# A change to a kernel

A Trainium2 kernel in Tile for eight cores. Each change is traced through the code before it is run; then its result is given, and at the end why.

## The inputs

From the reference program:

~~~python
D_MODEL = 1024
BATCH = 1
SEQ = 512
DEPTH = 2
CHUNK = 64
Q_BLOCK = 128
HEAD_DIM = 64
A_HEADS = 4
A_V_DIM = 2 * HEAD_DIM
B_HEADS = 8
B_KV_HEADS = 2
B_GROUP = B_HEADS // B_KV_HEADS
WINDOW = 128
W_CHUNKS = WINDOW // CHUNK
BAND = (W_CHUNKS + 1) * CHUNK
C_HEADS = 8
IDX_HEADS = 4
IDX_DIM = 32
TOPK_MAX = 256
NUM_BUCKETS = 32
MAX_DISTANCE = 1024
REL_HEADS = A_HEADS + B_HEADS + C_HEADS
N_BRANCH = 3
BRANCH_WIDTH = 512
N_GROUPS = 4
EXPERTS_PER_GROUP = 4
N_EXPERTS = N_GROUPS * EXPERTS_PER_GROUP
TOP_E = 2
EXPERT_FF = 256
EPS = 1e-6
NEG = -1e30
COL_SIZES = (A_HEADS * 2 * HEAD_DIM, A_HEADS * 2 * HEAD_DIM, A_HEADS * A_V_DIM,
             B_HEADS * HEAD_DIM, B_KV_HEADS * HEAD_DIM, B_KV_HEADS * HEAD_DIM,
             C_HEADS * HEAD_DIM, HEAD_DIM, HEAD_DIM,
             IDX_HEADS * IDX_DIM, IDX_DIM, IDX_HEADS)
IN_COLS = sum(COL_SIZES)
kernel_name = 'hybrid_chunk_causal_block'
_drawn_inputs = setup_float32
def setup_float32(seed: int = 0) -> dict:
    key = jax.random.key(0)
    ks = jax.random.split(key, 20)
    def nrm(k, shape, scale):
        return jax.random.normal(k, shape, jnp.float32) * scale
    return {
        'x': nrm(ks[0], (BATCH, SEQ, D_MODEL), 1.0),
        'rel_bias': nrm(ks[1], (NUM_BUCKETS, REL_HEADS), 0.5),
        'norm_mix_g': 1.0 + nrm(ks[2], (DEPTH, D_MODEL), 0.05),
        'w_in': nrm(ks[3], (DEPTH, D_MODEL, IN_COLS), D_MODEL ** -0.5),
        'qk_norm_g': 1.0 + nrm(ks[4], (DEPTH, N_BRANCH, 2, HEAD_DIM), 0.05),
        'diff_lambda': nrm(ks[5], (DEPTH, 4, HEAD_DIM), 0.1),
        'diff_subln_g': 1.0 + nrm(ks[6], (DEPTH, A_V_DIM), 0.05),
        'sinks': nrm(ks[7], (DEPTH, B_HEADS), 0.5),
        'w_branch': nrm(ks[8], (DEPTH, N_BRANCH, BRANCH_WIDTH, D_MODEL), BRANCH_WIDTH ** -0.5),
        'w_gate': nrm(ks[9], (DEPTH, D_MODEL, N_BRANCH * D_MODEL), D_MODEL ** -0.5),
        'b_gate': nrm(ks[10], (DEPTH, N_BRANCH * D_MODEL), 0.02),
        'w_out': nrm(ks[11], (DEPTH, D_MODEL, D_MODEL), D_MODEL ** -0.5),
        'norm_ffn_g': 1.0 + nrm(ks[12], (DEPTH, D_MODEL), 0.05),
        'w_router_group': nrm(ks[13], (DEPTH, D_MODEL, N_GROUPS), D_MODEL ** -0.5),
        'b_router_group': nrm(ks[14], (DEPTH, N_GROUPS), 0.01),
        'w_router_expert': nrm(ks[15], (DEPTH, D_MODEL, N_EXPERTS), D_MODEL ** -0.5),
        'b_router_expert': nrm(ks[16], (DEPTH, N_EXPERTS), 0.01),
        'w_ff_gate': nrm(ks[17], (DEPTH, N_EXPERTS, D_MODEL, EXPERT_FF), D_MODEL ** -0.5),
        'w_ff_up': nrm(ks[18], (DEPTH, N_EXPERTS, D_MODEL, EXPERT_FF), D_MODEL ** -0.5),
        'w_ff_down': nrm(ks[19], (DEPTH, N_EXPERTS, EXPERT_FF, D_MODEL), EXPERT_FF ** -0.5),
    }
def setup_float32(seed=0):
    import zlib
    import numpy as np
    out = dict(_drawn_inputs(seed))
    spreads = {}
    factors = {'sinks': 8.0, 'b_gate': 2.763, 'b_router_group': 3.116, 'b_router_expert': 3.148}
    for name, (base, spread) in spreads.items():
        noise = np.random.default_rng([zlib.crc32(name.encode()), seed]).standard_normal(out[name].shape)
        drawn = base * np.exp(spread * noise) if base else spread * noise
        out[name] = __import__('jax').numpy.asarray(drawn.astype(out[name].dtype))
    for name, factor in factors.items():
        out[name] = (out[name] * factor).astype(out[name].dtype)
    return out
def setup_inputs():
    return {k: jnp.asarray(v).astype(jnp.bfloat16) for k, v in setup_float32(0).items()}
~~~

## The kernel

This version passes the check below. Parts that the changes do not touch are left out, as marked.

~~~python
import math
import ml_dtypes
import numpy as np
import concourse.bass as bass
from concourse import mybir
A = mybir.ActivationFunctionType
O = mybir.AluOpType
X = mybir.AxisListType.X
F32 = mybir.dt.float32
F16 = mybir.dt.float16
BF = mybir.dt.bfloat16
G8 = [list(range(8))]
EPS = 1e-6
NEG = -1e30
AX8 = ("core_a", "core_b", "hbm")
def input_shard_spec():
    return {
        "x": (None, AX8, None),
        "w_branch": (None, None, None, AX8),
        "w_ff_gate": (None, AX8, None, None),
        "w_ff_up": (None, AX8, None, None),
        "w_ff_down": (None, AX8, None, None),
    }
def _bucket(rel):
    n = np.abs(rel)
    nf = np.maximum(n, 1).astype(np.float32)
    large = 8 + (np.log(nf / np.float32(8)).astype(np.float32) / np.float32(math.log(1024 / 8)) * np.float32(8)).astype(np.int32)
    large = np.minimum(large, 15)
    return np.where(rel > 0, 16, 0) + np.where(n < 8, n, large)
# ... lines 30 to 42 left out
    cb = np.concatenate([i128, np.full((128, 128), 1 / 1024), bd, rev, dup, np.full((128, 128), 1 / 128)], 1).astype(bf)
# ... lines 44 to 60 left out
def kernel(tc, ins, outs):
    nc = tc.nc
    from contextlib import ExitStack
    with ExitStack() as es:
        _body(tc, nc, ins, outs, es)
def _body(tc, nc, ins, outs, es):
    from contextlib import contextmanager
    ET = mybir.EngineType
# ... lines 69 to 76 left out
    tab = nc.dram_tensor("k_tab", [20, 1024], BF)
# ... lines 78 to 82 left out
    def ps(shape, dt=F32, tag="ps"):
        per = 2048 // (2 if dt in (F16, BF) else 4)
        t = pp.tile([128, per], dt, name=tag, tag=tag, bufs=4)
        n = 1
        for s in shape[1:]:
            n *= s
        v = t[0:shape[0], 0:n]
        if len(shape) == 3:
            v = v.rearrange("p (a b) -> p a b", a=shape[1])
        return v
    mm = nc.tensor.matmul
    V = nc.vector
    S = nc.scalar
    Pl = nc.gpsimd
    SP = nc.sync
    LNSET = "natural_log_exp_and_others"
    EXSET = "exp_and_others"
    def after(dma, ins_):
        tc.add_manual_dep(
            dma.ins, ins_.ins.name,
            mybir.DependencyInfo(mybir.DependencyClass.Sync, mybir.DependencyReason.DATA), reason="load order",
        )
    TAGS = {
# ... lines 106 to 111 left out
    def T(shape, dt, name, bufs=1):
        tag, bufs = TAGS.get(name, (name, bufs))
        return ap_.tile(shape, dt, name=name, tag=tag, bufs=bufs)
# ... lines 115 to 117 left out
    prm = cp.tile([16, 128], BF, name="prm")
    SP.dma_start(out=prm[:], in_=ins["norm_mix_g"][:, :].rearrange("l (k p) -> (l k) p", p=128))
    cb = cp.tile([128, 896], BF, name="cb")
    SP.dma_start(out=cb[:, 0:256], in_=cbd[:, 0:256])
    ident = cb[:, 0:128]
# ... lines 123 to 126 left out
    o128 = cb[:, 768:896]
    prm2 = cp.tile([32, 128], BF, name="prm2")
    qkr = ins["qk_norm_g"][:, :, :, :].rearrange("l b t d -> (l b t) d")
    W = [{}, {}]
    def load_s2(l):
        W[l]["s2"] = wp.tile([128, 8, 292], BF, name="ws2", tag="ws2")
        wi = ins["w_in"][l].rearrange("(k p) c -> p k c", p=128)
        return SP.dma_start(out=W[l]["s2"][:], in_=wi[:, :, 2816:3108])
    def load_s1(l):
        W[l]["s1"] = wp.tile([128, 8, 256], BF, name="ws1", tag="ws1")
        wi = ins["w_in"][l].rearrange("(k p) c -> p k c", p=128)
        return SP.dma_start(out=W[l]["s1"][:], in_=wi[:, :, 2048:2304])
    def load_kv(l, half, i0=0, i1=4):
        if half == 0 and i0 == 0:
            W[l]["kv"] = wp.tile([128, 8, 1024], BF, name="wkv", tag="w16")
        wi = ins["w_in"][l].rearrange("(k p) c -> p k c", p=128)
        first = None
        for i in range(i0, i1):
            d = SP.dma_start(
                out=W[l]["kv"][:, 2 * i:2 * i + 2, half * 512:half * 512 + 512],
                in_=wi[:, 2 * i:2 * i + 2, 512 + half * 512:1024 + half * 512],
            )
            first = first or d
        return first
    def load_q(l):
        W[l]["q"] = wp.tile([128, 8, 512], BF, name="wq", tag="wq")
        wi = ins["w_in"][l].rearrange("(k p) c -> p k c", p=128)
        for i in range(4):
            SP.dma_start(out=W[l]["q"][:, 2 * i:2 * i + 2, :], in_=wi[:, 2 * i:2 * i + 2, 0:512])
    def load_qt(l):
        W[l]["qt"] = wp.tile([128, 8, 128], BF, name="wqt", tag="wqt")
        return SP.dma_start(
            out=W[l]["qt"][:],
            in_=ins["w_in"][l, :, bass.ds(pid * 128 + (pid // 4) * 256 + 1536, 128)].rearrange("(k p) c -> p k c", p=128),
        )
    def load_g(l, n):
        w = W[l]
        if n == 0:
            w["g"] = wp.tile([128, 8, 3, 128], BF, name="wg", tag="wg")
        return SP.dma_start(
            out=w["g"][:, :, n, :],
            in_=ins["w_gate"][l, :, bass.ds(pid * 128 + n * 1024, 128)].rearrange("(k p) c -> p k c", p=128),
        )
    def load_b(l):
        w = W[l]
        w["b"] = wp.tile([128, 12, 128], BF, name="wb", tag="wb")
        first = None
        for n in range(3):
            d = SP.dma_start(out=w["b"][:, 4 * n:4 * n + 4, :], in_=ins["w_branch"][l, n].rearrange("(t p) c -> p t c", p=128))
            first = first or d
        return first
    def load_gb(l):
        first = load_g(l, 0)
        load_g(l, 1)
        load_g(l, 2)
        load_b(l)
        return first
    def load_o(l, i0=0, i1=8):
        if i0 == 0:
            W[l]["o"] = wp.tile([128, 8, 1024], BF, name="wo", tag="wo")
        first = None
        for i in range(i0, i1):
            d = SP.dma_start(out=W[l]["o"][:, i, :], in_=ins["w_out"][l, i * 128:(i + 1) * 128, :])
            first = first or d
        return first
    def load_ffe(l, e):
        w = W[l]
        if e == 0:
            w["fg"] = wp.tile([128, 2, 8, 256], BF, name="wfg", tag="wfg", bufs=1)
            w["fu"] = wp.tile([128, 2, 8, 256], BF, name="wfu", tag="wfu", bufs=1)
# ... lines 197 to 205 left out
    def load_fd(l):
        w = W[l]
        w["fd"] = wp.tile([128, 4, 1024], BF, name="wfd", tag="wfd", bufs=1)
        first = None
        for e in range(2):
            for f in range(2):
                d = SP.dma_start(out=w["fd"][:, 2 * e + f, :], in_=ins["w_ff_down"][l, e, f * 128:(f + 1) * 128, :])
                first = first or d
        return first
    def load_ff(l):
        load_ffe(l, 0)
        load_ffe(l, 1)
        load_fd(l)
# ... lines 219 to 221 left out
    mkh = cp.tile([128, 256], BF, name="mkh")
    jd = cp.tile([128, 256], F32, name="jd")
    rb = cp.tile([32, 20], BF, name="rb")
    oh = T([32, 1024], BF, "oh")
    ch = cp.tile([128, 192], F16, name="ch")
    mka = cp.tile([128, 704], BF, name="mka")
# ... lines 228 to 230 left out
    snk = cp.tile([128, 2, 4], BF, name="snk")
    bgt = cp.tile([128, 2, 3], BF, name="bgt")
    wr = cp.tile([128, 2, 8, 20], BF, name="wr")
    rbias = cp.tile([64, 2, 20], BF, name="rbias")
    selt = cp.tile([16, 256], F16, name="selt")
# ... lines 236 to 249 left out
    def mid_constants():
        Pl.dma_start(out=mka[:], in_=mkd[bass.ds(pid, 1), 0:704].to_broadcast([128, 704]))
        Pl.dma_start(out=ch[:], in_=chd[:, :])
        Pl.dma_start(out=lpt[:], in_=ins["diff_lambda"][:, :, :].rearrange("l f d -> (l f d)").unsqueeze(0).to_broadcast([128, 512]))
        for a in range(2):
            Pl.dma_start(
                out=snk[a * 64:(a + 1) * 64],
                in_=ins["sinks"][:, a::2].unsqueeze(0).to_broadcast([64, 2, 4]),
            )
        for l in range(2):
            for n in range(3):
                Pl.dma_start(
                    out=bgt[:, l, n:n + 1],
                    in_=ins["b_gate"][l:l + 1, bass.ds(pid * 128 + n * 1024, 128)].rearrange("o p -> p o"),
                )
    def late_constants():
        SP.dma_start(out=selt[:], in_=seld[:, bass.ds(pid * 256, 256)])
        for l in range(2):
            SP.dma_start(out=wr[:, l, :, 0:4], in_=ins["w_router_group"][l].rearrange("(k p) c -> p k c", p=128))
            SP.dma_start(out=wr[:, l, :, 4:20], in_=ins["w_router_expert"][l].rearrange("(k p) c -> p k c", p=128))
            SP.dma_start(out=rbias[:, l, 0:4], in_=ins["b_router_group"][l:l + 1, :].to_broadcast([64, 4]))
            SP.dma_start(out=rbias[:, l, 4:20], in_=ins["b_router_expert"][l:l + 1, :].to_broadcast([64, 16]))
    epst = cp.tile([128, 1], F32, name="epst")
    V.memset(epst[:], EPS)
    qbd = cp.tile([128, 12, 128], F16, name="qbd")
    V.memset(qbd[:], 0.0)
    kall = cp.tile([128, 10, 7, 64], F16, name="kall")
    vball = cp.tile([64, 10, 256], F16, name="vball")
    V.memset(kall[:, 0:2], 0.0)
    V.memset(vball[:, 0:2], 0.0)
    gl16 = cp.tile([64, 16], F32, name="gl16")
    el16 = cp.tile([64, 16], F32, name="el16")
    rep1 = cp.tile([64, 8], F32, name="rep1")
    rep2 = cp.tile([64, 8], F32, name="rep2")
    for t in (gl16, el16, rep1, rep2):
        V.memset(t[:], NEG)
    xT = cp.tile([128, 8, 64], F32, name="xT")
    pt = ps([128, 8, 64], BF)
    for k in range(8):
        nc.tensor.transpose(pt[:, k, :], xin[:, k * 128:(k + 1) * 128], ident[0:64, 0:64])
    V.tensor_copy(xT[:], pt)
    pc = cp.tile([128, 48], F32, name="pc")
    pt2 = ps([128, 16], BF)
    nc.tensor.transpose(pt2, prm[:], ident[0:16, 0:16])
    V.tensor_copy(pc[:, 0:16], pt2)
    def gq(l, b, t):
        i = 34 + (l * 3 + b) * 2 + t
        return pc[:, i:i + 1]
    lam_init = [0.8 - 0.6 * math.exp(-0.3 * l) for l in range(2)]
    def gains_setup():
        pt3 = ps([128, 32], BF)
        nc.tensor.transpose(pt3, prm2[:], ident[0:32, 0:32])
        V.tensor_copy(pc[:, 16:48], pt3)
        V.tensor_scalar(pc[:, 46:48], pc[:, 46:48], 0.125, None, O.mult)
        pcq = pc[:, 34:46].rearrange("p (a t) -> p a t", t=2)
        V.tensor_scalar(pcq[:, :, 0], pcq[:, :, 0], 0.125, None, O.mult)
        for l in range(2):
            V.tensor_scalar(pc[:, 32 + l:33 + l], pc[:, 32 + l:33 + l], 1.0 - lam_init[l], None, O.mult)
    sA = cp.tile([128, 2], F32, name="sA")
    nsnk = cp.tile([128, 2, 4], F32, name="nsnk")
    hb = cp.tile([128, 2, 3], F32, name="hb")
    wrf = cp.tile([128, 2, 8, 20], F32, name="wrf")
    bA = cp.tile([128, 4, 512], BF, name="bA")
    bC = cp.tile([128, 4, 512], BF, name="bC")
    bB = cp.tile([128, 4, 192], BF, name="bB")
    def bias_table():
        tsb = T([20, 1024], BF, "tsb")
        for j in range(2):
            p = ps([20, 512])
            mm(p, rb[:], oh[:, j * 512:(j + 1) * 512], start=True, stop=True)
            S.activation(tsb[:, j * 512:(j + 1) * 512], p, A.Copy)
        return SP.dma_start(out=tab[:, :], in_=tsb[:])
    def win(h0, t0, hstep, n):
        base = tab[h0:h0 + 1, bass.ds(t0, 256)]
        return bass.AP(base.tensor, base.offset, [[1, 64], [hstep * 1024, 4], [1, n]])
    def load_bias(which):
        first = None
        for a in range(2):
            sl = slice(a * 64, (a + 1) * 64)
            if which == 0:
                d = SP.dma_start(out=bA[sl], in_=win(0, 448 - pid * 64, 1, 512))
            elif which == 1:
                d = SP.dma_start(out=bB[sl], in_=win(4 + a, 320, 2, 192))
            else:
                d = SP.dma_start(out=bC[sl], in_=win(12 + a, 448 - pid * 64, 2, 512))
            first = first or d
        return first
    lps = cp.tile([128, 2, 2], F32, name="lps")
    lpe = cp.tile([128, 2, 2], F32, name="lpe")
    def lam_sums():
        lpv = lpt[:].rearrange("p (l f t d) -> p l f t d", l=2, f=2, t=2)
        lpp = T([128, 4, 64], F32, "rl")
        V.tensor_tensor(lpp[:].rearrange("p (l f) d -> p l f d", l=2), lpv[:, :, :, 0, :], lpv[:, :, :, 1, :], O.mult)
        V.tensor_reduce(lps[:].rearrange("p l f -> p (l f)"), lpp[:], X, O.add)
    def lam_diff():
        V.memset(sA[:], 1.0)
        for l in range(2):
            V.tensor_tensor(sA[64:128, l:l + 1], lpe[64:128, l, 1:2], lpe[64:128, l, 0:1], O.subtract)
        for l in range(2):
            V.tensor_scalar(sA[64:128, l:l + 1], sA[64:128, l:l + 1], -lam_init[l], None, O.add)
        V.tensor_scalar(nsnk[:], snk[:], -1.0, None, O.mult)
    def rstd_of(out, p, scale=1.0):
        n = p.shape[0]
        S.activation(out, p, A.Ln, bias=epst[0:n], scale=scale)
        S.activation(out, out, A.Exp, scale=-0.5)
    class Norm:
        def __init__(self, gi, hname):
            self.gi = gi
            self.sq = T([128, 8, 64], BF, "sq")
            self.xg = T([128, 8, 64], F32, "xg")
            self.p = ps([128, 64])
            self.hname = hname
        def piece(self, a, b):
            S.activation(self.sq[:, a:b], xT[:, a:b], A.Square)
            for k in range(a, b):
                mm(self.p, o1024, self.sq[:, k, :], start=(k == 0), stop=(k == 7))
            V.tensor_tensor(
                self.xg[:, a:b], xT[:, a:b],
                pc[:, self.gi + a:self.gi + b].unsqueeze(2).to_broadcast([128, b - a, 64]), O.mult,
            )
        def finish(self):
            r = T([128, 64], F32, "nr")
            rstd_of(r[:], self.p)
            self.h = T([128, 8, 64], F16, self.hname)
            for a in (0, 4):
                self.last = V.tensor_tensor(
                    self.h[:, a:a + 4], self.xg[:, a:a + 4], r[:].unsqueeze(1).to_broadcast([128, 4, 64]), O.mult
                )
            return self.h
    @contextmanager
    def coll(sems, souts, stream=None):
        with tc.collective(replica_groups=G8, shared_outs=souts, sems=sems, stream=stream) as cc:
            yield cc
# ... lines 383 to 385 left out
    for l in range(2):
# ... lines 387 to 392 left out
        with coll(6, [kix[:], kall[:, 2:10], vball[:, 2:10], vall[:], hall[:], qrv[:]]) as cc:
# ... lines 394 to 400 left out
            kis = T([128, 64], F16, "kis")
            kis_i = S.activation(kis[:], kpi, A.Copy)
            i0 = cc.remote_dma_broadcast_einops(kix[:], kis[:], remote_sem=cc.sems[0], repeat="R p f -> S p R f")
            cc.wait_inc(cc.sems[0], i0, acquire=[kix[:]])
            def hall_send():
                i4 = cc.remote_dma_broadcast_einops(
                    hall[:].rearrange("p r t c -> p r (t c)"), h[:].rearrange("p t c -> p (t c)"),
                    remote_sem=cc.sems[4], repeat="R p f -> S p R f",
                )
                cc.wait_inc(cc.sems[4], i4, acquire=[hall[:]])
            hall_send()
            if l == 0:
                after(load_s1(0), kis_i)
                load_qt(0)
                mid_constants()
            qi = ps([128, 64])
            for k in range(8):
                mm(qi, w["s2"][:, k, 128:256], h[:, k, :], start=(k == 0), stop=(k == 7))
            qis = T([128, 64], F16, "qis")
            S.activation(qis[:], qi, A.Copy)
            wi_ = ps([128, 4])
            for a in range(2):
                for k in range(8):
                    mm(wi_[a * 64:(a + 1) * 64], h[:, k, :], w["s2"][:, k, 288:292], start=(k == 0), stop=(k == 7))
            wis = T([128, 4], F32, "wis")
            wis_i = V.tensor_copy(wis[:], wi_)
            if l == 0:
                gains_setup()
                bias_table()
                load_q(0)
                load_bias(0)
            def q_proj(b):
                p = ps([128, 4, 64])
                for t in range(4):
                    for k in range(8):
                        mm(p[:, t, :], w["q"][:, k, t * 128:(t + 1) * 128], h[:, k, :], start=(k == 0), stop=(k == 7))
                qsq = T([128, 4, 64], BF, "qsq", 2)
                S.activation(qsq[:], p, A.Square)
                return p, qsq
            def q_rstd(qsq):
                sp = ps([128, 4, 64])
                mm(sp, bd64, qsq[:], start=True, stop=True)
                qr = T([128, 4, 64], F32, "qr", 2)
                rstd_of(qr[:], sp)
                return qr
            def q_scale(b, p, qr, a):
                sl = slice(a * 64, (a + 1) * 64)
                V.scalar_tensor_tensor(
                    qbd[sl, b * 4:(b + 1) * 4, sl], p[sl], gq(l, b, 0)[sl], qr[sl], O.mult, O.mult
                )
            qtp = {}
            def qt_mm(k0, k1):
                if k0 == 0:
                    qtp[0] = ps([128, 512])
                for k in range(k0, k1):
                    mm(qtp[0], w["qt"][:, k, :], hall[:, :, k, :], start=(k == 0), stop=(k == 7))
            def qt_send():
                p = qtp[0]
                qsq = T([128, 512], BF, "qsqt")
                S.activation(qsq[:], p, A.Square)
                sp = ps([128, 512])
                mm(sp, bd64, qsq[:], start=True, stop=True)
                qr = T([128, 512], F32, "qrt")
                rstd_of(qr[:], sp)
                qs = T([128, 512], F16, "qst")
                gc = pc[:, 46 + l:47 + l]
                if l == 0:
                    V.scalar_tensor_tensor(qs[:], p, gc, qr[:], O.mult, O.mult)
                else:
                    S.activation(qs[:], p, A.Copy, scale=gc)
                    Pl.tensor_tensor(qs[:], qs[:], qr[:], O.mult)
                i5 = cc.remote_dma_broadcast_einops(
                    qrv[:], qs[:].rearrange("p (s c) -> p s c", s=8), remote_sem=cc.sems[5], rearrange="R p S c -> S p R c",
                )
                cc.wait_inc(cc.sems[5], i5, acquire=[qrv[:]])
            def qt_fill():
                for a in range(2):
                    sl = slice(a * 64, (a + 1) * 64)
                    Pl.tensor_copy(qbd[sl, 4:12, sl], qrv[sl])
            kp = ps([128, 7, 64])
            def k_projA():
                for t in range(4):
                    for k in range(8):
                        mm(kp[:, t, :], w["kv"][:, k, t * 128:(t + 1) * 128], h[:, k, :], start=(k == 0), stop=(k == 7))
            def k_projB():
                for t, src, c0 in ((6, w["s2"], 0), (4, w["s1"], 0), (5, w["s1"], 64)):
                    for a in range(2):
                        for k in range(8):
                            mm(
                                kp[a * 64:(a + 1) * 64, t, :], src[:, k, c0:c0 + 64], h[:, k, :],
                                start=(k == 0), stop=(k == 7), tile_position=(0, a * 64),
                            )
                ksq = T([128, 7, 64], BF, "ksq")
                S.activation(ksq[:], kp, A.Square)
                return ksq
            def k_rstd(ksq):
                ksp = ps([128, 7, 64])
                mm(ksp, bd64, ksq[:], start=True, stop=True)
                kr = T([128, 7, 64], F32, "kr")
                rstd_of(kr[:], ksp)
                return kr
            def k_send(kr):
                ks = T([128, 7, 64], F16, "ks")
                V.scalar_tensor_tensor(ks[:, 0:4], kp[:, 0:4], gq(l, 0, 1), kr[:, 0:4], O.mult, O.mult)
                V.scalar_tensor_tensor(ks[:, 4:6], kp[:, 4:6], gq(l, 1, 1), kr[:, 4:6], O.mult, O.mult)
                ki = V.scalar_tensor_tensor(ks[:, 6], kp[:, 6], gq(l, 2, 1), kr[:, 6], O.mult, O.mult)
                i1 = cc.remote_dma_broadcast_einops(
                    kall[:, 2:10].rearrange("p r t c -> p r (t c)"), ks[:].rearrange("p t c -> p (t c)"),
                    remote_sem=cc.sems[1], repeat="R p f -> S p R f",
                )
                cc.wait_inc(cc.sems[1], i1, acquire=[kall[:, 2:10]])
                return ki
            vs = T([64, 640], F16, "vs")
            vbs = T([64, 256], F16, "vbs")
            def v_proj1():
                vp = ps([64, 512])
                for k in range(8):
                    mm(vp, h[:, k, :], w["kv"][:, k, 512:1024], start=(k == 0), stop=(k == 7))
                return vp
            def v_proj2():
                vp2 = ps([64, 192])
                for k in range(8):
                    mm(vp2[:, 128:192], h[:, k, :], w["s2"][:, k, 64:128], start=(k == 0), stop=(k == 7))
                for k in range(8):
                    mm(vp2[:, 0:128], h[:, k, :], w["s1"][:, k, 128:256], start=(k == 0), stop=(k == 7))
                return vp2
            def v_send(vp, vp2):
                S.activation(vs[:, 0:512], vp, A.Copy)
                S.activation(
                    vs[:, 512:640].rearrange("p (t d) -> p t d", t=2),
                    vp2[:, 128:192].unsqueeze(1).to_broadcast([64, 2, 64]), A.Copy,
                )
                i3 = cc.remote_dma_broadcast_einops(
                    vall[:], vs[:], remote_sem=cc.sems[3], repeat="R (b j) f -> S (R j) b f", sizes={"b": 4, "j": 16}
                )
                cc.wait_inc(cc.sems[3], i3, acquire=[vall[:]])
                vbs_i = S.activation(
                    vbs[:].rearrange("p (g t d) -> p g t d", g=2, t=2),
                    vp2[:, 0:128].rearrange("p (g d) -> p g d", g=2).unsqueeze(2).to_broadcast([64, 2, 2, 64]), A.Copy,
                )
                i2 = cc.remote_dma_broadcast_einops(
                    vball[:, 2:10], vbs[:], remote_sem=cc.sems[2], repeat="R p f -> S p R f"
                )
                cc.wait_inc(cc.sems[2], i2, acquire=[vball[:, 2:10]])
                return vbs_i
            acc = T([128, 256], F32, "acc")
            def idx_mm():
                pl = [ps([128, 256], tag="sc") for _ in range(4)]
                for hh in range(4):
                    sl = slice(hh * 32, (hh + 1) * 32)
                    for a in range(2):
                        mm(pl[hh][a * 64:(a + 1) * 64], qis[sl, :], kix[sl, 4 * a:4 * a + 4, :], start=True, stop=True)
                return pl
            rls = {}
            def idx_relu(pl, hh):
                rls[hh] = T([128, 256], F32, "rl", 2)
                S.activation(rls[hh][:], pl[hh], A.Relu)
            def idx_acc(hh):
                V.scalar_tensor_tensor(
                    acc[:], rls[hh][:], wis[:, hh:hh + 1], (mkh[:] if hh == 0 else acc[:]), O.mult, O.add
                )
            def idx_order():
                u = T([128, 256], F32, "rl", 2)
                S.activation(u[:], acc[:], A.Abs)
                V.tensor_tensor(u[:], u[:], jd[:], O.mult)
                V.tensor_tensor(acc[:], acc[:], u[:], O.subtract)
            Lst = T([128, 128], F32, "Lst")
            wk = T([128, 256], F32, "wk")
            nk = [0]
            def tk(n):
                for _ in range(n):
                    i = nk[0]
                    if i > 30:
                        return
                    nk[0] += 1
                    r = i // 2
                    src = acc if r == 0 else wk
                    if i % 2 == 0:
                        V.max(Lst[:, 8 * r:8 * r + 8], src[:])
                    else:
                        V.match_replace(wk[:], Lst[:, 8 * r:8 * r + 8], src[:], -3e38)
            if l == 0:
                pl = idx_mm()
                for hh in range(4):
                    idx_relu(pl, hh)
                    idx_acc(hh)
                k_projA()
                idx_order()
                ksq = k_projB()
                kr = k_rstd(ksq)
                qt_mm(0, 8)
                tk(2)
                lam_sums()
                tk(1)
                ki = k_send(kr)
                S.activation(lpe[:], lps[:], A.Exp)
                after(load_kv(0, 1), ki)
                load_bias(1)
                load_g(0, 0)
                load_bias(2)
                load_g(0, 1)
                q0 = q_proj(0)
                tk(4)
                qt_send()
                qr0 = q_rstd(q0[1])
                tk(2)
                q_scale(0, q0[0], qr0, 0)
                tk(1)
                q_scale(0, q0[0], qr0, 1)
                lam_diff()
                tk(4)
                qt_fill()
            else:
                k_projA()
                pl = idx_mm()
                idx_relu(pl, 0)
                idx_relu(pl, 1)
                ksq = k_projB()
# ... lines 619 to 630 left out
                vp = v_proj1()
                tk(1)
                q_scale(0, q0[0], qr0, 0)
                tk(1)
                q_scale(0, q0[0], qr0, 1)
                qt_send()
                tk(6)
        os_ = T([128, 12, 64], F16, "os")
        oall = T([128, 8, 12, 64], F16, "oall")
        tg = T([128, 3, 512], F16, "tg")
        stA = {}
        def A_score(t):
            p = ps([128, 512], tag="sc")
            mm(p, revm, bA[:, t], start=True, stop=False)
            if l == 0:
                mm(p, o128, mka[:, 0:512], start=False, stop=False)
            mm(p, qbd[:, t], kall[:, 2:10, t, :], start=False, stop=True)
            return p
        def softmax_e(p):
            nm = T([128, 1], F32, "nm", 4)
            red = V.tensor_reduce(nm[:], p, X, O.max, negate=True)
            e = T([128, 512], F16, "e", 3)
            sm = T([128, 1], F32, "sm", 4)
            S.activation(
                e[:].rearrange("p (b r j) -> p r b j", r=8, b=4), p.rearrange("p (r b j) -> p r b j", r=8, b=4),
                A.Exp, bias=nm[:], accum_out=sm[:],
            )
            return e, sm, red
        def A_recip(st):
            rr = T([128, 1], F32, "rr", 4)
            V.reciprocal(rr[:], st[1][:])
            dd = T([128, 64], F16, "dd", 4)
            Pl.tensor_scalar(dd[:], dsel, rr[:], sA[:, l:l + 1], O.mult, O.mult)
            return dd
        def A_tr(st, dd):
            e = st[0]
            pT = ps([128, 4, 64])
            for b in range(4):
                mm(pT[:, b, :], e[:, b * 128:(b + 1) * 128], dd[:], start=True, stop=True)
            pTs = T([128, 4, 64], F16, "pTs", 4)
            S.activation(pTs[:], pT, A.Copy)
            return pTs
        def A_pv(t, pTs):
            for b in range(4):
                mm(oA[:, t, :], vall[:, b, t * 128:(t + 1) * 128], pTs[:, b, :], start=(b == 0), stop=(b == 3))
# ... lines 676 to 682 left out
        def B_score(j):
            p = ps([128, 2, 192])
            mm(p, revm, bB[:, 2 * j:2 * j + 2], start=True, stop=False)
            if l == 0:
                mm(p, o128, mka[:, 512:704].unsqueeze(1).to_broadcast([128, 2, 192]), start=False, stop=False)
            for i in range(2):
                mm(p[:, i, :], qbd[:, 4 + 2 * j + i], kB[:, :, j, :], start=False, stop=(i == 1))
            return p
        def B_exp(pB):
            V.tensor_tensor(nmB[:], nmB[:], nsnk[:, l], O.min)
            sB = T([128, 4], F32, "sB")
            V.tensor_tensor(sB[:], nmB[:], nsnk[:, l], O.subtract)
            for i in range(4):
                S.activation(eB[:, i], pB[i // 2][:, i % 2, :], A.Exp, bias=nmB[:, i:i + 1], accum_out=smB[:, i:i + 1])
            S.activation(esB[:], sB[:], A.Exp)
        def B_diag():
            V.tensor_tensor(smB[:], smB[:], esB[:], O.add)
            V.reciprocal(smB[:], smB[:])
            for i in range(4):
                V.tensor_scalar(dB[:, i], identh, smB[:, i:i + 1], None, O.mult)
        def B_tr(j):
            pT = ps([64, 4, 128])
            for i in range(4):
                mm(pT[:, i, :], eB[:, i, j * 64:(j + 1) * 64], dB[:, i], start=True, stop=True)
            pTs = T([64, 4, 128], F16, "pTB", 3)
            S.activation(pTs[:], pT, A.Copy)
            return pTs
        def B_pv(pTl):
            oB = ps([128, 4, 128])
            for g in range(2):
                for j in range(3):
                    mm(
                        oB[:, 2 * g:2 * g + 2], vB[:, j, g * 128:(g + 1) * 128], pTl[j][:, 2 * g:2 * g + 2],
                        start=(j == 0), stop=(j == 2),
                    )
            for a in range(2):
                sl = slice(a * 64, (a + 1) * 64)
                bo = S.activation(os_[sl, 4:8, :], oB[sl, :, sl], A.Copy)
            return bo
        gps = {}
        def gate_mm(n, k0=0, k1=8):
            if k0 == 0:
                gps[n] = ps([128, 512])
            for k in range(k0, k1):
                mm(gps[n], w["g"][:, k, n, :], hall[:, :, k, :], start=(k == 0), stop=(k == 7))
            return gps[n]
        def warm(n, cols=512):
            junk = ps([128, 512])
            for _ in range(n):
                mm(junk[:, 0:cols], ident, bA[:, 0, 0:cols], start=True, stop=True)
        def gate_act(n, p):
            S.activation(tg[:, n], p, A.Tanh, bias=hb[:, l, n:n + 1], scale=0.5)
        def gate_raw(n):
            S.activation(tg[:, n], gps[n], A.Copy)
        def gate_fin(n):
            S.activation(tg[:, n], tg[:, n], A.Tanh, bias=hb[:, l, n:n + 1], scale=0.5)
        sel = T([128, 256], BF, "sel")
        def select():
            Lsw = T([128, 128], F32, "Lsw")
            V.tensor_copy(Lsw[0:64], Lst[64:128])
            V.tensor_copy(Lsw[64:128], Lst[0:64])
            V.tensor_tensor(Lst[:], Lst[:], Lsw[:, ::-1], O.max)
            thr = T([128, 1], F32, "thr")
            V.tensor_reduce(thr[:], Lst[:], X, O.min)
            V.tensor_scalar(sel[:], acc[:], thr[:], None, O.is_lt)
        def out_A():
            osq = T([128, 4, 64], BF, "osq")
            S.activation(osq[:], oA, A.Square)
            sp = ps([128, 4, 64])
            mm(sp, o128, osq[:], start=True, stop=True)
            orr = T([128, 4, 64], F32, "orr")
            rstd_of(orr[:], sp)
            return orr
        def C_score(t):
            p = ps([128, 512], tag="sc")
            mm(p, revm, bC[:, t], start=True, stop=False)
            if l == 0:
                mm(p, o128, mka[:, 0:512], start=False, stop=False)
            mm(p, qbd[:, 8 + t], kall[:, 2:10, 6, :], start=False, stop=False)
            return p
        pa = [A_score(t) for t in range(4)]
        if l == 1:
            vp2 = v_proj2()
            vi = v_send(vp, vp2)
            after(load_b(1), vi)
            load_o(1)
            load_ff(1)
        Pl.tensor_copy(kB[:], kall[:, bass.ds(pid, 3), 4:6, :])
        st0 = softmax_e(pa[0])
        tk(1)
        st1 = softmax_e(pa[1])
        tk(1)
        dd0 = A_recip(st0)
        pts0 = A_tr(st0, dd0)
        if l == 0:
            vp = v_proj1()
        st2 = softmax_e(pa[2])
        dd1 = A_recip(st1)
        tk(1)
        pts1 = A_tr(st1, dd1)
        st3 = softmax_e(pa[3])
        dd2 = A_recip(st2)
        tk(1)
        pts2 = A_tr(st2, dd2)
        tk(1)
        dd3 = A_recip(st3)
        if l == 0:
            vp2 = v_proj2()
            vi = v_send(vp, vp2)
            after(load_g(0, 2), vi)
            load_b(0)
            late_constants()
        pts3 = A_tr(st3, dd3)
        if l == 1:
            qt_fill()
        Pl.tensor_copy(vB[:], vball[:, bass.ds(pid, 3), :])
        if l == 0:
            pb0 = B_score(0)
            pb1 = B_score(1)
            pC = [C_score(t) for t in range(4)]
        oA = ps([128, 4, 64])
        A_pv(0, pts0)
        A_pv(1, pts1)
        A_pv(2, pts2)
        A_pv(3, pts3)
        orr = out_A()
        if l == 1:
            pb0 = B_score(0)
            pb1 = B_score(1)
        tk(2)
        V.tensor_reduce(nmB[:, 0:2], pb0, X, O.max, negate=True)
        tk(1)
        V.tensor_reduce(nmB[:, 2:4], pb1, X, O.max, negate=True)
        tk(1)
        B_exp((pb0, pb1))
        S.preload_act_table_set(EXSET)
        if l == 1:
            pC = [C_score(t) for t in range(4)]
        gate_mm(0)
        tk(2)
        V.scalar_tensor_tensor(os_[:, 0:4], oA, pc[:, 32 + l:33 + l], orr[:], O.mult, O.mult)
        tk(1)
        B_diag()
        tk(1)
        pTl = [B_tr(0), B_tr(1), B_tr(2)]
        gate_raw(0)
        gate_mm(1)
        bo = B_pv(pTl)
        gate_raw(1)
        if l == 0:
            after(load_o(0, 0, 4), bo)
        tk(31)
        select()
        if l == 0:
            V.tensor_scalar(hb[:], bgt[:], 0.5, None, O.mult)
        with coll(2, [oall[:]]) as cc:
# ... lines 839 to 843 left out
            def C_sel(t):
                for a in range(2):
                    mm(pC[t][:, a * 256:(a + 1) * 256], dupm[a], sel[:], start=False, stop=(a == 1))
            def C_recip(st):
                rr = T([128, 1], F32, "rr", 4)
                V.reciprocal(rr[:], st[1][:])
                return rr
            def C_dd(rr):
                dd = T([128, 128], F16, "ddC", 4)
                V.tensor_scalar(dd[:], identh, rr[:], None, O.mult)
                return dd
            def C_tr(st, dd):
                e = st[0]
                pT = ps([128, 4, 128], tag="sc")
                for b in range(4):
                    mm(pT[:, b, :], e[:, b * 128:(b + 1) * 128], dd[:], start=True, stop=True)
                return pT
            def C_copy(pT, how):
                pTs = T([128, 4, 128], F16, "pTC", 4)
                if how == 0:
                    S.activation(pTs[:], pT, A.Copy)
                elif how == 1:
                    V.tensor_copy(pTs[:], pT)
                else:
                    S.activation(pTs[:, 0:2], pT[:, 0:2], A.Copy)
                    V.tensor_copy(pTs[:, 2:4], pT[:, 2:4])
                return pTs
            def C_pv(t, pTs):
                for b in range(4):
                    mm(oC[:, t, :], vall[:, b, 512:640], pTs[:, b, :], start=(b == 0), stop=(b == 3))
            for t in range(4):
                C_sel(t)
            st0 = softmax_e(pC[0])
            st1 = softmax_e(pC[1])
            st2 = softmax_e(pC[2])
            gate_mm(2, 0, 3)
            d0 = C_dd(C_recip(st0))
            st3 = softmax_e(pC[3])
            d1 = C_dd(C_recip(st1))
            pt0 = C_tr(st0, d0)
            pt1 = C_tr(st1, d1)
            pts0 = C_copy(pt0, 1)
            pts1 = C_copy(pt1, 0)
            d2 = C_dd(C_recip(st2))
            pt2 = C_tr(st2, d2)
            d3 = C_dd(C_recip(st3))
            pts2 = C_copy(pt2, 0)
            pt3 = C_tr(st3, d3)
            pts3 = C_copy(pt3, 2)
            oC = ps([128, 4, 128])
            C_pv(0, pts0)
            C_pv(1, pts1)
            C_pv(2, pts2)
            C_pv(3, pts3)
            gate_mm(2, 3, 8)
            S.activation(os_[0:64, 8:12, :], oC[0:64, :, 0:64], A.Copy)
            osc_i = V.tensor_copy(os_[64:128, 8:12, :], oC[64:128, :, 64:128])
            i2 = cc.remote_dma_broadcast_einops(
                oall[:, :, 8:12, :].rearrange("p r t c -> p r (t c)"), os_[:, 8:12].rearrange("p t c -> p (t c)"),
                remote_sem=cc.sems[1], repeat="R p f -> S p R f",
            )
            cc.wait_inc(cc.sems[1], i2, acquire=[oall[:, :, 8:12, :]])
            if l == 0:
                after(load_o(0, 4, 8), osc_i)
                for which, (b_, m_) in enumerate(((bA, mka[:, 0:512]), (bB, mka[:, 512:704]), (bC, mka[:, 0:512]))):
                    Pl.tensor_tensor(b_[:], b_[:], m_.unsqueeze(1).to_broadcast([128, 4, m_.shape[1]]), O.add)
            gate_fin(0)
            gate_fin(1)
            gate_act(2, gps[2])
        S.preload_act_table_set(LNSET)
        sacc = None
        for n in range(3):
# ... lines 916 to 919 left out
            if n == 2:
                warm(2)
            for c_, r_ in zip(hs, rs):
                for t in range(4):
                    mm(p[:, c_], w["b"][:, n * 4 + t, :], oall[:, r_, n * 4 + t, :], start=(t == 0), stop=(t == 3))
            for c_ in hs:
                V.scalar_tensor_tensor(sn[:, c_], tg[:, n, c_], 1.0, p[:, c_], O.add, O.mult)
            if n:
                for c_ in hs:
                    sn_i = V.tensor_tensor(sn[:, c_], sn[:, c_], sacc[:, c_], O.add)
            sacc = sn
        if l == 0:
            after(load_ffe(0, 0), sn_i)
        warm(9)
        sT = T([128, 8, 64], F16, "sT")
        with coll(1, [sT[:]]) as cc:
# ... lines 936 to 941 left out
        for hf in range(2):
# ... lines 943 to 947 left out
            if hf:
                warm(3)
            elif l == 0:
                after(load_ffe(0, 1), zi)
            xs_ = xT[:, 4 * hf:4 * hf + 4]
            V.scalar_tensor_tensor(xs_, zp, 0.5, xs_, O.mult, O.add)
            nm2.piece(4 * hf, 4 * hf + 4)
        warm(4)
        h2 = nm2.finish()
        sq, xg = nm2.sq, nm2.xg
# ... lines 958 to 960 left out
        with coll(4, [h2all[:], gall[:]]) as cc:
            for j, (a, b) in enumerate(((0, 2), (2, 5), (5, 8))):
                i1 = cc.remote_dma_broadcast_einops(
                    h2all[:, :, a:b].rearrange("p r t c -> p r (t c)"),
# ... lines 965 to 978 left out
            lo = T([64, 20], F32, "lo")
            V.scalar_tensor_tensor(lo[:], lg, rc[:], rbias[:, l], O.mult, O.add)
            V.tensor_copy(gl16[:, 0:4], lo[:, 0:4])
            m8 = T([64, 8], F32, "m8r")
# ... lines 983 to 1025 left out
                def part_mm(p, wt, k0, k1):
                    r = None
                    for k in range(k0, k1):
                        r = mm(p, w[wt][:, e, k, f * 128:(f + 1) * 128], h2all[:, :, k, :], start=(k == 0), stop=(k == 7))
                    return r
# ... lines 1031 to 1051 left out
            def gate_b(e):
                pg = ps([128, 512])
                mm(pg, selt[:, e * 128:(e + 1) * 128], gall[:].rearrange("p r c -> p (r c)"), start=True, stop=True)
                gb = T([128, 512], F16, "gb", 2)
                S.activation(gb[:], pg, A.Copy)
                gbs.append(gb)
            def gmul(i):
                V.tensor_tensor(hid[i][:], hid[i][:], gbs[i // 2][:], O.mult)
# ... lines 1060 to 1091 left out
        def piece_of(t, j):
            a, b = pieces[j]
            return t[:, a * 512:b * 512].rearrange("p (s f) -> p s f", s=8)
        if l == 1:
            xall = wp.tile([64, 8, 1024], BF, name="xall", tag="w16")
        else:
            nm1 = Norm(8, "hT")
        with coll(3, [recv[:]]) as cc:
# ... lines 1100 to 1127 left out
            def summed(j):
                a, b = pieces[j]
                rv = piece_of(recv, j)
                p = ps([128, b - a, 64])
                for r in range(8):
                    mm(p, identh, rv[:, r].rearrange("p (t c) -> p t c", c=64), start=(r == 0), stop=(r == 7))
                return p
            if l == 0:
                def add(j, p):
                    a, b = pieces[j]
                    V.tensor_tensor(xT[:, a:b], p, xT[:, a:b], O.add)
                    nm1.piece(a, b)
# ... lines 1140 to 1172 left out
~~~

## The check

Each version is built for the chip and then run in the instruction-level simulator with its race detector on. The run must end, and the outputs must be finite and agree with the reference within bounds. A version can fail by a data race, a semaphore race, a deadlock, NaN or inf, wrong values, a read of memory that it has not written, or a refusal by the build. The simulator fills memory that was never written with NaN and refuses most reads of bytes that still belong to an earlier tile. Tile gives a tile its slot at its first write; tiles of one tag take their slots in the order in which the code first writes them, while other ready work may be reordered; a deadlock over slots is found when the kernel is built.

## Change 1, to the kernel above

~~~diff
--- before.py
+++ after.py
@@ -352,6 +352,10 @@
         n = p.shape[0]
         S.activation(out, p, A.Ln, bias=epst[0:n], scale=scale)
         S.activation(out, out, A.Exp, scale=-0.5)
+    def warm(n, cols=512):
+        junk = ps([128, 512])
+        for _ in range(n):
+            mm(junk[:, 0:cols], ident, cb[:, 0:cols], start=True, stop=True)
     class Norm:
         def __init__(self, gi, hname):
             self.gi = gi
@@ -410,8 +414,6 @@
                 cc.wait_inc(cc.sems[4], i4, acquire=[hall[:]])
             hall_send()
             if l == 0:
-                after(load_s1(0), kis_i)
-                load_qt(0)
                 mid_constants()
             qi = ps([128, 64])
             for k in range(8):
@@ -425,6 +427,8 @@
             wis = T([128, 4], F32, "wis")
             wis_i = V.tensor_copy(wis[:], wi_)
             if l == 0:
+                after(load_s1(0), wis_i)
+                load_qt(0)
                 gains_setup()
                 bias_table()
                 load_q(0)
@@ -464,8 +468,9 @@
                 rstd_of(qr[:], sp)
                 qs = T([128, 512], F16, "qst")
                 gc = pc[:, 46 + l:47 + l]
+                r = None
                 if l == 0:
-                    V.scalar_tensor_tensor(qs[:], p, gc, qr[:], O.mult, O.mult)
+                    r = V.scalar_tensor_tensor(qs[:], p, gc, qr[:], O.mult, O.mult)
                 else:
                     S.activation(qs[:], p, A.Copy, scale=gc)
                     Pl.tensor_tensor(qs[:], qs[:], qr[:], O.mult)
@@ -473,6 +478,7 @@
                     qrv[:], qs[:].rearrange("p (s c) -> p s c", s=8), remote_sem=cc.sems[5], rearrange="R p S c -> S p R c",
                 )
                 cc.wait_inc(cc.sems[5], i5, acquire=[qrv[:]])
+                return r
             def qt_fill():
                 for a in range(2):
                     sl = slice(a * 64, (a + 1) * 64)
@@ -580,11 +586,11 @@
                     else:
                         V.match_replace(wk[:], Lst[:, 8 * r:8 * r + 8], src[:], -3e38)
             if l == 0:
+                k_projA()
                 pl = idx_mm()
                 for hh in range(4):
                     idx_relu(pl, hh)
                     idx_acc(hh)
-                k_projA()
                 idx_order()
                 ksq = k_projB()
                 kr = k_rstd(ksq)
@@ -596,20 +602,20 @@
                 S.activation(lpe[:], lps[:], A.Exp)
                 after(load_kv(0, 1), ki)
                 load_bias(1)
-                load_g(0, 0)
-                load_bias(2)
-                load_g(0, 1)
                 q0 = q_proj(0)
                 tk(4)
-                qt_send()
                 qr0 = q_rstd(q0[1])
-                tk(2)
+                V.tensor_tensor(bA[:], bA[:], mka[:, 0:512].unsqueeze(1).to_broadcast([128, 4, 512]), O.add)
                 q_scale(0, q0[0], qr0, 0)
                 tk(1)
                 q_scale(0, q0[0], qr0, 1)
+                warm(3)
+                qi_ = qt_send()
+                after(load_g(0, 0), qi_)
+                load_bias(2)
+                load_g(0, 1)
                 lam_diff()
-                tk(4)
-                qt_fill()
+                tk(3)
             else:
                 k_projA()
                 pl = idx_mm()
@@ -642,8 +648,6 @@
         def A_score(t):
             p = ps([128, 512], tag="sc")
             mm(p, revm, bA[:, t], start=True, stop=False)
-            if l == 0:
-                mm(p, o128, mka[:, 0:512], start=False, stop=False)
             mm(p, qbd[:, t], kall[:, 2:10, t, :], start=False, stop=True)
             return p
         def softmax_e(p):
@@ -726,10 +730,6 @@
             for k in range(k0, k1):
                 mm(gps[n], w["g"][:, k, n, :], hall[:, :, k, :], start=(k == 0), stop=(k == 7))
             return gps[n]
-        def warm(n, cols=512):
-            junk = ps([128, 512])
-            for _ in range(n):
-                mm(junk[:, 0:cols], ident, bA[:, 0, 0:cols], start=True, stop=True)
         def gate_act(n, p):
             S.activation(tg[:, n], p, A.Tanh, bias=hb[:, l, n:n + 1], scale=0.5)
         def gate_raw(n):
@@ -768,43 +768,38 @@
             load_o(1)
             load_ff(1)
         Pl.tensor_copy(kB[:], kall[:, bass.ds(pid, 3), 4:6, :])
-        st0 = softmax_e(pa[0])
+        st = [None] * 4
+        dd = [None] * 4
+        st[0] = softmax_e(pa[0])
         tk(1)
-        st1 = softmax_e(pa[1])
+        st[1] = softmax_e(pa[1])
         tk(1)
-        dd0 = A_recip(st0)
-        pts0 = A_tr(st0, dd0)
+        dd[0] = A_recip(st[0])
+        st[2] = softmax_e(pa[2])
+        tk(1)
+        dd[1] = A_recip(st[1])
+        st[3] = softmax_e(pa[3])
+        tk(1)
+        dd[2] = A_recip(st[2])
+        tk(1)
+        dd[3] = A_recip(st[3])
         if l == 0:
             vp = v_proj1()
-        st2 = softmax_e(pa[2])
-        dd1 = A_recip(st1)
-        tk(1)
-        pts1 = A_tr(st1, dd1)
-        st3 = softmax_e(pa[3])
-        dd2 = A_recip(st2)
-        tk(1)
-        pts2 = A_tr(st2, dd2)
-        tk(1)
-        dd3 = A_recip(st3)
-        if l == 0:
             vp2 = v_proj2()
             vi = v_send(vp, vp2)
             after(load_g(0, 2), vi)
             load_b(0)
             late_constants()
-        pts3 = A_tr(st3, dd3)
-        if l == 1:
-            qt_fill()
+        pts = [A_tr(st[t], dd[t]) for t in range(4)]
+        qt_fill()
         Pl.tensor_copy(vB[:], vball[:, bass.ds(pid, 3), :])
         if l == 0:
             pb0 = B_score(0)
             pb1 = B_score(1)
             pC = [C_score(t) for t in range(4)]
         oA = ps([128, 4, 64])
-        A_pv(0, pts0)
-        A_pv(1, pts1)
-        A_pv(2, pts2)
-        A_pv(3, pts3)
+        for t in range(4):
+            A_pv(t, pts[t])
         orr = out_A()
         if l == 1:
             pb0 = B_score(0)
@@ -881,12 +876,14 @@
             st3 = softmax_e(pC[3])
             d1 = C_dd(C_recip(st1))
             pt0 = C_tr(st0, d0)
+            gate_mm(2, 3, 4)
             pt1 = C_tr(st1, d1)
+            gate_mm(2, 4, 5)
+            d2 = C_dd(C_recip(st2))
+            d3 = C_dd(C_recip(st3))
             pts0 = C_copy(pt0, 1)
             pts1 = C_copy(pt1, 0)
-            d2 = C_dd(C_recip(st2))
             pt2 = C_tr(st2, d2)
-            d3 = C_dd(C_recip(st3))
             pts2 = C_copy(pt2, 0)
             pt3 = C_tr(st3, d3)
             pts3 = C_copy(pt3, 2)
@@ -895,7 +892,7 @@
             C_pv(1, pts1)
             C_pv(2, pts2)
             C_pv(3, pts3)
-            gate_mm(2, 3, 8)
+            gate_mm(2, 5, 8)
             S.activation(os_[0:64, 8:12, :], oC[0:64, :, 0:64], A.Copy)
             osc_i = V.tensor_copy(os_[64:128, 8:12, :], oC[64:128, :, 64:128])
             i2 = cc.remote_dma_broadcast_einops(
@@ -905,7 +902,7 @@
             cc.wait_inc(cc.sems[1], i2, acquire=[oall[:, :, 8:12, :]])
             if l == 0:
                 after(load_o(0, 4, 8), osc_i)
-                for which, (b_, m_) in enumerate(((bA, mka[:, 0:512]), (bB, mka[:, 512:704]), (bC, mka[:, 0:512]))):
+                for which, (b_, m_) in enumerate(((bB, mka[:, 512:704]), (bC, mka[:, 0:512]))):
                     Pl.tensor_tensor(b_[:], b_[:], m_.unsqueeze(1).to_broadcast([128, 4, m_.shape[1]]), O.add)
             gate_fin(0)
             gate_fin(1)
~~~

### Trace

1. The hunks in order.
 (a) `warm` moves to the top of `_body`; it reads `cb[:, 0:cols]` instead of `bA[:, 0, 0:cols]`; tag "ps".
 (b) `load_s1(0)` and `load_qt(0)` move after `wis_i`, and the gate of `load_s1` becomes `wis_i`; SBUF `ws1`, `wqt`.
 (c) `qt_send` returns `r`, the vector write of `qs` in layer 0.
 (d) Layer 0: `k_projA()` goes before `idx_mm()`; `kp` ("ps"), `pl` ("sc").
 (e) Layer 0: `qt_send` goes after `q_scale`, with `warm(3)` before it; `bA` gets `mka` added; `load_g(0, 0)`, `load_bias(2)` and `load_g(0, 1)` wait for `qi_`; `qt_fill` leaves; fewer `tk`.
 (f) `A_score` loses its mask matmul.
 (g) The A phase runs four `softmax_e` and `A_recip` before any `A_tr`; `qt_fill` follows for both layers; tags "e", "rr", "dd", "ps".
 (h) C phase: `gate_mm(2, ...)` is split into more ranges, and `d2`, `d3` come earlier.
 (i) The late fold of `mka` into `bA` is dropped.

2. Hunk (a). Do the bytes read by `warm` exist, and is 512 columns in range? `cb = cp.tile([128, 896], BF, name="cb")`, so 0:512 lies inside. Columns 0:256 are loaded by the printed DMA; the load of the rest is left out, but `o128 = cb[:, 768:896]` and the other constants come from the same tile. `junk` has 512 fp32, one bank of 2 KiB, and nobody reads it. Both operands are bf16 on 128 partitions with `start=True`, so each product overwrites. `ps`, `mm`, `ident` and `cb` are bound above the new definition.

3. Hunk (b). Can the later loads close a cycle? `wis_i` copies `wi_`, which needs `h` and `w["s2"]` only. `load_s1` then writes `ws1`, first read in `k_projB`; `wqt` is first read in `qt_mm(0, 8)`. Both calls precede these in the code, so the dictionary keys exist and each reader depends on the DMA. The loads queued behind on SP (`bias_table`'s store, `load_q`, `load_bias(0)`) feed nothing that `wis_i` needs.

4. Hunk (d). `kp` takes a "ps" bank at `k_projA`. Its first writer needs `h` and the first half of `wkv`, neither of which comes from the index product. `pl` uses the four "sc" banks, which `idx_relu` reads out in turn before `A_score` needs them. `kp` and the `pl` tiles lie in separate banks, so `start=True` in one clears no bits of the other.

5. Hunk (e), PSUM slots. The "ps" tiles are first written in the order `kp`, `ksp`, `qtp[0]`, `q0[0]`, `sp` of `q_rstd`, `junk`, `sp` of `qt_send`. With four slots, `sp` of `q_rstd` needs one of `kp` or `ksp` back: `ksp` ends at `rstd_of(kr, ksp)` and `kp` at `k_send`, both earlier and independent. `junk` takes another. The last `sp` needs one more: `q0[0]` ends at the two `q_scale`, and the `q_rstd` bank at its Ln. `qtp[0]` stays live until `qs` is written, alongside that `sp`. At most four are live at any time, and none waits on a later tile.

6. Hunk (e), the gate. Is `qi_` a real instruction? The call is in the `l == 0` branch, and there `r = V.scalar_tensor_tensor(qs[:], p, gc, qr[:], ...)`, so it is not `None`. It depends on `qtp[0]`, `gc` and `qr`; none of them needs `wg`, `bC` or `load_g(0, 1)`. `load_kv(0, 1)` and `load_bias(1)` are queued before the gated load. `load_g(0, 0)` still allocates `w["g"]` before `load_g(0, 1)` and the later `load_g(0, 2)`. `bC` is first read in `C_score`, well after.

7. Hunks (e), (f), (i), the mask. Does layer 0 receive it exactly once? Before, `mm(p, o128, mka[:, 0:512])` added sum over 128 rows of v/128 = v, since `mka` is broadcast to all partitions. Now `bA[p, t, c] + mka[c]` goes through `revm`. A permutation of rows leaves a term that is constant over rows unchanged, provided `revm` has one 1 per column, as the name says; `_consts` is partly left out. The final fold loop loses the `bA` entry, so layer 1 gets the mask once as well, not twice. Both versions of layer 1 use this folded form, so the magnitude meets the same softmax.

8. Who writes `bA` and `mka` before the add? `load_bias(0)` writes both halves of `bA`, and `mid_constants()` writes `mka`; both calls come earlier, and Tile orders the read after the DMAs. The add has two bf16 SBUF inputs starting at partition 0, so the case of two inputs in different quadrants does not arise; the step-0 middle dimension is an element step. Output and first input are the same pattern, and `tensor_tensor` has no 2-port mode that would split it. `A_score` reads `bA` after it in the code, so a dependency stands. `C_score` keeps its own mask matmul in layer 0 with raw `bC`, which is still folded at the end.

9. Hunk (e)/(g), `qt_fill`. Does any score read `qbd[:, 4:12]` before the fill? In layer 0 `B_score` and `C_score` now stand after `qt_fill()`; `A_score` reads only t = 0..3, which `q_scale` writes. The off-diagonal zeros come from the memset. The read of `qrv` is now outside the collective's block, but `cc.wait_inc(cc.sems[5], i5, acquire=[qrv[:]])` remains inside `qt_send`, and the reads of `kall` and `vall` after the block stand on acquires of their own. All cores send before they wait here, so no core's fill blocks its own send. GpSimd touches SBUF only.

10. Hunk (g), the "e" slots. `e = T([128, 512], F16, "e", 3)` as printed: unless `TAGS`, which is left out, gives "e" another tag or count, st[0], st[1], st[2] take the three slots, and st[3] must wait for st[0]'s release. That release is `A_tr(st[0], dd[0])`, later in the code. Is this a cycle? `A_tr(0)` needs `e0`, `dd[0]` and a "ps" bank. `dd[0]` needs `sm0`, `rr` (4 buffers) and `sA`. The bank order is `vp`, `vp2`, `pT0`, ...; `v_proj1` and `v_proj2` need `h` and weights only, and occupy two of four banks, leaving `pT0` and `pT1`. Nothing in that chain requires st[3]; the only tag order it must keep is that of "ps", which st[3] does not write. `dd[3]` does wait for st[3], but it is the fourth of four in "dd" and follows `dd[0]`.

11. The same point on engine order. If queues kept source order, ACT would hold st[3]'s exponential ahead of `v_send`, and the PE would still pass through `v_proj1`, `v_proj2` and `A_tr(0)`, whose inputs are ready: `vp` and `vp2` need no evacuation before `pT0`. With three slots, the exponential gets slot 0 after `A_tr(0)`. So even the strict order proceeds on the PE. `pT2` then waits for the evacuation of `vp`, `vp2` or `pT0` by ACT, all downstream of st[3] and not upstream. In layer 1 `vp2` and `v_send` come before st[0], so the banks are freer.

12. The rest of (g). `pTs` has four buffers and four live tiles. "nm", "sm", "rr" and "dd" each hold four. The indices `st[t]`, `dd[t]`, `pts[t]` match t = 0, 1, 2, 3. `C_score`'s "sc" banks come back when each `softmax_e` has read `pa[t]`. `TAGS` is left out; the names are unchanged.

13. Hunk (e) count of `tk`. Layer 0 issues 2+1+4+1+3 = 11 where there were 14; five more follow in the A phase in either version, and `tk(31)` runs on until i reaches 30. `select()` follows it.

14. Hunk (h). The ranges 0:3, 3:4, 4:5, 5:8 cover k = 0..7 once; `start` is at 0 and `stop` at 7, in the bank of `gps[2]` alone. `d3` needs st3, whose "e" slot, if there are only three, is freed by `C_tr(st0, d0)`; that needs `d0` and a "sc" bank, freed when st0 has read `pC[0]`. `pts0`'s vector copy, now after `d3`, is not needed by either. `pt2` takes `pC[2]`'s bank. "ddC" has four buffers.

15. Weighing. No step leaves a fault. The riskiest new access is st[3]'s fourth write into the "e" slots, closed, if they are three, by `pT = ps([128, 4, 64])` with its matmuls on `e0` and `dd[0]`, which need nothing from st[3]. What remains is the unprinted tag table. The forecast is that the version passes.

Verdict before the run: it passes the check (chance of passing: 86 in 100).

### Result

The version passed the check.

## Why change 1 passed

A near version read memory that it had not written, or went out of bounds:

~~~text
concourse.bass_interp.WorkerFailure: Worker process crashed during simulation: 1 (exit code 1), 2 (exit code 1), 3 (exit code 1), 4 (exit code 1), 5 (exit code 1), 6 (exit code 1), 7 (exit code 1), 8 (exit code 1)
Worker 1 raised RuntimeError: Attempt to read data for sbuf tensor bC_191 (id: 39) accessed memory that's uninitialized
(The other workers' errors are in this exception's `raised`, and on stderr.)
~~~

From that version to this one:

~~~diff
--- before.py
+++ after.py
@@ -356,5 +356,5 @@
         junk = ps([128, 512])
         for _ in range(n):
-            mm(junk[:, 0:cols], ident, bC[:, 0, 0:cols], start=True, stop=True)
+            mm(junk[:, 0:cols], ident, cb[:, 0:cols], start=True, stop=True)
     class Norm:
         def __init__(self, gi, hname):
~~~

The change moves `warm` ahead of its old place and calls it in layer 0 as `warm(3)`, before `qt_send()`. The place that could most easily break is the operand that this earlier call reads. In this version the line is `mm(junk[:, 0:cols], ident, cb[:, 0:cols], start=True, stop=True)`, and `cb` is a constant tile whose load starts with `SP.dma_start(out=cb[:, 0:256], in_=cbd[:, 0:256])`, long before.

The near version has `bC[:, 0, 0:cols]` on that line. `bC` is written by `load_bias(2)`, which this change places after `qi_ = qt_send()`, so after `warm(3)` in the code. A read that precedes every write in program order has no producer to depend on, and the simulator stopped with "tensor bC_191 ... accessed memory that's uninitialized". The two versions differ in this one operand only.

The rule, that never-written memory may as a rule not be read, comes from the check and the message. The values of the product do not matter, since nothing reads `junk`. The mask also stays right in the printed lines: `bA` takes `mka` once, before `A_score`, and the late fold no longer lists `bA`.

On a chip. No chip run of this version is shown, and a pass in the simulator leaves that open.

The trace in hindsight. The forecast was right. Step 2 decided it: `warm` reads `cb`, 0:512 lies within its 896 columns, and `cb` is loaded early; the load of columns 256 and up is left out, which the pass settles. Step 9 is right that the read of `qrv` is now outside the collective's block: by the printed indentation the block opened by `with coll(6, ...)` ends before `os_`, and the old layer 1 `qt_fill()` already stood outside it, at the place of the new call, so only layer 0's call moved. Step 1 is false in "to the top of `_body`": the hunk puts `warm` just after `rstd_of`. Step 15 names the "e" slots as the riskiest access; the near version failed at the operand of `warm` instead. Steps 7 and 12 rest on left-out lines, `revm` and `TAGS`; the pass settles both for this check.

To carry over. When a helper is moved to an earlier call, check for each operand it reads that the write of those bytes precedes the new first call in the code, even if its result is unused.
